# A change to a kernel

A Trainium2 kernel in raw Bass. Each change is traced through the code before it is run; then its result is given, and at the end why.

## The inputs

From the reference program:

~~~python
D_MODEL = 1024
BATCH = 1
SEQ = 512
DEPTH = 1
GRID_W = 64
CTX_LEN = 256
N_MIXERS = 2
N_CONV_LAYERS = (DEPTH + N_MIXERS - 1) // N_MIXERS
N_DELTA_LAYERS = DEPTH // N_MIXERS
CONV_WIDTH = 31
DN_HEADS = 8
DN_HEAD_DIM = D_MODEL // DN_HEADS
DN_SHORT_CONV = 5
DN_CHUNK = 64
N_DIRS = 2
DN_QKV = 3 * D_MODEL
DN_IN = 4 * D_MODEL + 2 * N_DIRS * DN_HEADS
FFN_HIDDEN = 4 * D_MODEL
EPS = 1e-6
DEPTH_2 = 2
N_DIFF_HEADS = 6
DIFF_HEAD_DIM = 64
DIFF_V_DIM = 2 * DIFF_HEAD_DIM
N_FOURIER_GROUPS = 4
FOURIER_GROUP_DIM = 64
ATTN_QK_W = N_DIFF_HEADS * 2 * DIFF_HEAD_DIM
ATTN_V_W = N_DIFF_HEADS * DIFF_V_DIM
FOURIER_W = N_FOURIER_GROUPS * FOURIER_GROUP_DIM
EVEN_IN_W = 2 * ATTN_QK_W + ATTN_V_W + FOURIER_W
EVEN_MIX_W = ATTN_V_W + FOURIER_W
CONV_K = 3
N_EXPERTS = 16
EC_CAPACITY_FACTOR = 2
D_EXPERT = 1024
ROPE_BASE = 10000.0
Q_BLOCK = 128
N_EVEN = (DEPTH_2 + 1) // 2
N_ODD = DEPTH_2 // 2
_drawn_inputs = setup_inputs
def setup_inputs(seed=0):
    out = dict(first_inputs(seed))
    for name, value in second_inputs(seed + 1).items():
        if name != "x":
            out[name + "_2"] = value
    return out
def setup_inputs(seed=0):
    import zlib
    import numpy as np
    out = dict(_drawn_inputs(seed))
    spreads = {}
    factors = {'norm1_g': 8.0,
     'norm2_g': 4.751,
     'conv_b_pw1': 8.0,
     'conv_b_dw': 6.403,
     'conv_ln_g': 8.0,
     'conv_ln_b': 8.0,
     'conv_b_pw2': 6.919,
     'norm_mix_2': 4.344,
     'norm_ffn_2': 5.709,
     'attn_q_norm_2': 8.0,
     'attn_k_norm_2': 8.0,
     'lam_q2_2': 3.125,
     'lam_k2_2': 2.686,
     'attn_subln_2': 8.0}
    for name, (base, spread) in spreads.items():
        noise = np.random.default_rng([zlib.crc32(name.encode()), seed]).standard_normal(out[name].shape)
        drawn = base * np.exp(spread * noise) if base else spread * noise
        out[name] = __import__('jax').numpy.asarray(drawn.astype(out[name].dtype))
    for name, factor in factors.items():
        out[name] = (out[name] * factor).astype(out[name].dtype)
    return out
~~~

## The kernel

This version passes the check below. Parts that the changes do not touch are left out, as marked.

~~~python
from contextlib import ExitStack
import numpy as np
import concourse.bass as bass
from concourse import mybir
F32 = mybir.dt.float32
ALU = mybir.AluOpType
ACT = mybir.ActivationFunctionType
AX = mybir.AxisListType
P = 128
D = 1024
DT = D // P
N = 512
# ... lines 13 to 20 left out
SHIFTS = 4
ROUNDS = (TAPS + SHIFTS - 1) // SHIFTS
# ... lines 23 to 27 left out
E = 16
CAP = 2 * N // E
PAIRS = E // 2
H = N // 2
# ... lines 32 to 75 left out
        at, w = KCOL[name]
# ... lines 77 to 92 left out
    put("stack", np.tile(np.eye(32), (SHIFTS, 1)))
# ... lines 94 to 101 left out
def block_kernel(nc, A, out):
    def blk(w, r0, c0):
        return w[r0:r0 + D, c0:c0 + N].rearrange("(k p) n -> p k n", p=P)
# ... lines 105 to 112 left out
    def add(src, release, slot=None):
        n = len(stream)
        stream.append((src, n % RING if slot is None else slot))
        owner_release.append(release)
        return n
    def add_mod(rnd):
        a, part = divmod(rnd, 3)
# ... lines 120 to 135 left out
                       ("tile_done", T_PW1[2 * b + 1] + 2))
# ... lines 137 to 141 left out
    for half in range(2):
# ... lines 143 to 153 left out
                release = ("tile_done", T_W2[half] + 4 * nh + 3) if kq else ("w2_half", 2 * half + nh + 1)
# ... lines 155 to 177 left out
    T_WO = tiles(["dve"] * 8)
# ... lines 179 to 181 left out
    T_U = []
    UNITS = [(part, half) for half in range(2) for part in (1, 2, 0)]
# ... lines 184 to 190 left out
    add_route(0)
    for part, half in UNITS:
        T_U.append(tiles(["dve", "act" if part == 1 else "dve", "dve", "dve"]))
# ... lines 194 to 200 stand in the diff
    MOE_BLOCKS = 12 * PAIRS
    loads = [0] * RING
    landed_at = []
# ... lines 204 to 206 left out
    for n, (src, slot) in enumerate(stream):
# ... lines 208 to 221 left out
    with ExitStack() as ctx:
        def sb(name, shape, dt=F32):
            return ctx.enter_context(nc.sbuf_tensor(name, shape, dt))
        S = {}
# ... lines 226 to 228 left out
        psum = ctx.enter_context(nc.psum_tensor("psum", [P, 8, 512], F32))
        STAT, MISC = 6, 7
        SCATTER = (6, 7, 4)
        ring = sb("ring", [P, RING * BLK])
        xT = sb("xT", [P, DT, N])
        hT = sb("hT", [P, DT, N])
        arena = sb("arena", [P, 12288])
# ... lines 236 to 238 left out
        mod_rows = sb("mod_rows", [P, N])
        mod_raw = sb("mod_raw", [P, 9, 2, 16])
        modv = sb("modv", [P, 4, 48])
        gain = sb("gain", [P, 8, DT])
        gain1 = sb("gain1", [P, DT])
        sq = sb("sq", [P, 2, N])
        rms = sb("rms", [P, N])
        rstd = sb("rstd", [P, N])
        tmp = sb("tmp", [P, 2, N])
# ... lines 248 to 253 left out
        qk_ms = sb("qk_ms", [P, 15, 8])
# ... lines 255 to 263 left out
        def const(name):
            at, w = KCOL[name]
            return K[:, at:at + w]
# ... lines 267 to 279 left out
        def carve(base, at, *shape):
            n = int(np.prod(shape))
            v = base[:, at:at + n]
            if len(shape) == 2:
                v = v.rearrange("p (a b) -> p a b", a=shape[0])
            if len(shape) == 3:
                v = v.rearrange("p (a b c) -> p a b c", a=shape[0], b=shape[1])
            return v
        rw_gain = lam_in[:, :, :].rearrange("p a b -> p (a b)").rearrange("p (l k e) -> p l k e", l=2, k=DT)
# ... lines 289 to 311 left out
        feature_w = carve(ntok, 0, DT, 2)
        x_ms, x_rms, x_inv = (carve(ntok, 16 + 8 * m, 2, NT) for m in range(3))
        c_ms, c_rms, c_inv = (ntok[:, 40 + 2 * m:42 + 2 * m] for m in range(3))
        x_sum = [carve(arena, 10240 + N * m, N) for m in range(2)]
        x_sq = [sq[:, 0, :], sq[:, 1, :], tmp[:, 0, :], tmp[:, 1, :], carve(arena, 11264, N), carve(arena, 11776, N)]
# ... lines 317 to 329 left out
        in_m1, in_u2 = carve(rms, 0, 2, H), carve(rstd, 0, 2, H)
# ... lines 331 to 341 left out
        o_inv = carve(arena, 9728, HEADS * P)
        o_parts = ((0, HEADS - 1), (HEADS - 1, HEADS))
        sum_sq = ntok[:, 16:40]
        zpad = carve(arena, 0, 4, N + 2)
        mixed = carve(arena, 4 * (N + 2), DT, N)
        m1_sb, u2_sb, u3_sb = (carve(arena, 6152 + N * m, 2, H) for m in range(3))
        wsum = [carve(arena, 8192 + 1024 * m, 4, H) for m in range(4)]
# ... lines 349 to 354 stand in the diff
        gselT = carve(arena, 6144, N)
        sil = carve(arena, 6656, 2, N)
        act_e = carve(arena, 7680, 2, N)
        aeT = carve(arena, 8704, DT, P)
        y_sb = carve(arena, 9728, D)
        hot = carve(arena, 10752, NT, 2, CAP)
        left = carve(arena, 11776, N)[0:E, :]
# ... lines 362 to 366 left out
        for name in (
            "vec_in", "taps_in", "x_in", "ctx_in", "const_in", "const_rest", "small_in", "stored",
            "tile_done", "act_free", "dve_free", "act_link", "dve_link", "pool_link", "pads_zero",
            "tap_pad", "taps_ready", "c_silu", "mod_part", "w2_half", "mod_row",
            "mod_row_sb", "mod_turned", "mod_raw_ready", "mod_ready",
            "sq_ready", "sq_used", "rms_ready", "scaled", "h_ready",
# ... lines 373 to 387 stand in the diff
        def emptied(t0):
            return lambda j: (FREE[tile_free[t0 + j][0]], tile_free[t0 + j][1])
        def moe_added(layer, j):
            return S["acc_added"], 8 * (PAIRS * (layer + 1) - 1) + j + 2
        def score_banks(b):
            return 3 * b
        def score_set(b):
            return psum[:, 3 * b:3 * b + 3, :].rearrange("p a b -> p (a b)").rearrange("p (c k) -> p c k", c=2)
        def w_quarter(slot, r, c):
            return slot_ap(slot)[:, 4 * r:4 * r + 4, H * c:H * c + H]
# ... lines 398 to 407 left out
        def bank_pair(t):
            return psum[:, t % 6, :].rearrange("p (i n) -> p i n", i=2)
# ... lines 410 to 415 left out
        BATCHES = [(0, 2), (2, 4), (4, 5), (5, 9), (9, 11), (11, 15)]
# ... lines 417 to 426 left out
        def arrived(eng, n):
            slot, value = landed_at[n]
            eng.wait_ge(landed[slot], value)
            return slot_like(slot, stream[n][0])
        NORM1, LN, NORM2, FFN0, MIX1, FFN1 = range(6)
        MIX0 = "mix0"
        BIASED = {NORM1: 0, LN: 1, MIX0: 2}
# ... lines 434 to 440 stand in the diff
        def rows(eng, dst, src, landing="vec_in"):
            eng.dma_start(dst, src).then_inc(S[landing], 16)
        block = ctx.enter_context(nc.Block())
        @block.sync
        def _(sp):
            def load(n):
                src, slot = stream[n]
                if prev_of[n] is not None:
                    name, value = owner_release[prev_of[n]]
                    sp.wait_ge(S[name], value)
                if isinstance(src, list):
                    for m, dst in enumerate(slot_like(slot, src)):
                        sp.dma_start(dst, src[m]).then_inc(landed[slot], 16)
                else:
                    sp.dma_start(slot_like(slot, src), src).then_inc(landed[slot], 16)
            def load_experts(layer):
                def given_back(m):
                    for e in range(2):
                        own = [n for n in range(FIRST if layer == 0 else SECOND)
                               if stream[n][1] == (s0 + 2 * m + e) % RING][-1]
                        name, value = owner_release[own]
# ... lines 462 to 475 left out
                def load_half(i, m, w, half, name, value, step=0, alone=None):
                    for e in range(2):
                        sp.wait_ge(S[name], value + step * e)
# ... lines 479 to 485 left out
                def load_piece(i, m, w, half, k0, k1, done):
                    for e in range(2):
                        slot = (s0 + 2 * m + e) % RING
                        src = w[2 * i + e:2 * i + e + 1, :, half, k0 * D:k1 * D]
                        sp.dma_start(ring[:, slot * BLK + k0 * D:slot * BLK + k1 * D], src.rearrange("e p n -> p (e n)"))\
                            .then_inc(S[done] if done else landed[slot], 16)
                first, last = PAIRS * layer, PAIRS * (layer + 1) - 1
                given_back(0)
                load_half(0, 0, gate, 0, "up_done", 2 * first + 1)
                given_back(1)
# ... lines 496 to 502 stand in the diff
                load_gate_alone(1)
                sp.wait_ge(S["gate_done"], 2 * first + 2)
                src = down[1:2, :, 0, :]
                slot = (s0 + 9) % RING
                sp.dma_start(ring[:, slot * BLK:(slot + 1) * BLK], src.rearrange("e p n -> p (e n)"))\
# ... lines 508 to 574 left out
        def _(pool):
            link_n = [0]
            def link(ins):
                link_n[0] += 1
                ins.then_inc(S["pool_link"], 1)
                pool.wait_ge(S["pool_link"], link_n[0])
# ... lines 581 to 606 left out
                        pool.tensor_tensor(rms[:, :], sq[:, 0, :], sq[:, 1, :], ALU.add).then_inc(S["sq_used"], 2)
                    else:
                        pool.tensor_tensor(rms[:, :], rms[:, :], sq[:, g % 2, :], ALU.add).then_inc(S["sq_used"], 1)
# ... lines 610 to 622 left out
            pool.tensor_copy(feature_w[:, :, 0], const("ones_d")[:, 0:DT]).then_inc(S["feature_w"], 1)
            pool.tensor_tensor(feature_w[:, :, 1], final_g, final_g, ALU.mult).then_inc(S["feature_w"], 1)
            pool.wait_ge(S["feature_w"], 2)
            pool.tensor_tensor(feature_w[:, :, 1], feature_w[:, :, 1], feature_w[:, :, 0], ALU.mult).then_inc(S["feature_w"], 1)
            stack = const("stack").unsqueeze(1).unsqueeze(1).to_broadcast([P, ROUNDS, SHIFTS, 32])
# ... lines 628 to 631 left out
                    pool.wait_ge(S["tile_done"], T_CV[PE_CONV[m - 2]] + 1)
# ... lines 633 to 664 left out
                pool.tensor_tensor(rw_gain[:, layer, :, :], rw[:, layer, :, :], g, ALU.mult).then_inc(S["router_gain"], 1)
# ... lines 666 to 672 left out
                    pool.tensor_tensor(x_sum[c], x_sum[c], x_sq[2 * m - 2 + c], ALU.add).then_inc(S["x_sq_used"], 1)
# ... lines 674 to 696 left out
        def _(act):
# ... lines 698 to 708 left out
            for m, name in enumerate(("attn_q_norm_2", "attn_k_norm_2")):
                for half in range(2):
                    rows(act, vec_rows[120 + m:121 + m, 1, half * HD:(half + 1) * HD], A[name])
            rows(act, vec_rows[122:123, 1, :], A["attn_subln_2"])
            link_n = [0]
            def link(ins):
# ... lines 715 to 723 stand in the diff
                    act.activation(sq[:, g % 2, 0:width], src[:, j, :], ACT.Square).then_inc(S["sq_ready"], 1)
            def root(n, width=N):
                act.wait_ge(S["sq_used"], DT * n + DT)
                if n:
                    act.wait_ge(S["scaled"], DT * SCALES[n])
                act.activation(rms[:, 0:width], psum[:, STAT, 0:width], ACT.Sqrt, bias=eps[:, 0:1])\
                    .then_inc(S["rms_ready"], 1)
            def late_squares(ready):
                for j in range(SUMMED[MIX1], DT):
                    act.wait_ge(*ready(j))
                    act.activation(late_sq[j - SUMMED[MIX1]], xT[:, j, :], ACT.Square).then_inc(S["late_sq"], 1)
            def token_root(n):
                if n == NORM2:
                    act.wait_ge(S["sq_used"], DT * NORM2 + DT)
                else:
                    act.wait_ge(S["n_ms"], 1)
                act.activation(n_tok[:, 0, :], psum[:, STAT, 0:NT], ACT.Sqrt, bias=eps[:, 0:1])\
                    .then_inc(S["rms_ready"], 1)
# ... lines 742 to 774 left out
                    act.wait_ge(S["tile_done"], t + 1)
# ... lines 776 to 792 left out
                act.wait_ge(S["tile_done"], t + 1)
# ... lines 794 to 816 left out
                act.wait_ge(S["tile_done"], t + 1)
# ... lines 818 to 855 left out
                    act.wait_ge(S["tile_done"], t + 2)
# ... lines 857 to 887 left out
            act.wait_ge(S["tile_done"], T_W1[1] + 16)
# ... lines 889 to 911 left out
                act.wait_ge(S["tile_done"], T_C + m + 1)
# ... lines 913 to 926 left out
                act.wait_ge(S["tile_done"], t + 1)
# ... lines 928 to 931 left out
            def qk_root(m):
                lo, hi = BATCHES[m]
# ... lines 934 to 983 left out
                act.wait_ge(S["tile_done"], T_IC[3] + t + 1)
# ... lines 985 to 988 left out
            act.wait_ge(S["tile_done"], T_IU[3] + 2)
# ... lines 990 to 995 left out
                        act.wait_ge(S["tile_done"], T_F1 + 3)
# ... lines 997 to 999 left out
                    act.wait_ge(S["tile_done"], t + 1)
# ... lines 1001 to 1030 left out
            def heads_root(part):
                lo, hi = o_parts[part]
# ... lines 1033 to 1050 left out
            def logit_parts(layer):
                act.wait_ge(S["logit_parts"], layer + 1)
                act.activation(tmp[:, 0, :], psum[:, MISC, :], ACT.Copy).then_inc(S["logit_parts_sb"], 1)
            squares(FFN0, xT, emptied(T_WO), js=range(DT - 1))
# ... lines 1055 to 1061 stand in the diff
                act.activation(aff[:, :, :], logits[:, :, :], ACT.Exp).then_inc(S["soft_exp"], 1)
                for m, t in enumerate(T_H[layer]):
                    half, tt = divmod(m, NT)
                    act.wait_ge(S["tile_done"], t + 1)
# ... lines 1066 to 1068 left out
            def experts(layer):
# ... lines 1070 to 1091 left out
                first = PAIRS * layer
# ... lines 1093 to 1106 left out
            experts(0)
            squares(MIX1, xT, lambda j: moe_added(0, j), js=range(SUMMED[MIX1]))
            late_squares(lambda j: moe_added(0, j))
# ... lines 1110 to 1129 stand in the diff
        def _(pe):
            def begin(t):
                if t >= 6:
                    e, v = tile_free[t - 6]
                    pe.wait_ge(FREE[e], v)
                return psum[:, t % 6, :]
            def dense(t, w, col, src, kts, width=N, start=True, stop=True, ready=None):
                bank = psum[:, t % 6, :]
                for k in range(kts):
                    if ready is not None:
                        pe.wait_ge(*(ready(k) if callable(ready) else (S[ready[0]], ready[1] + k + 1)))
                    ins = pe.matmul(bank[:, 0:width], w[:, k, col:col + P], src(k), start=start and k == 0,
                                    stop=stop and k == kts - 1)
                return ins
# ... lines 1144 to 1150 left out
                ins.then_inc(S["tile_done"], 1)
# ... lines 1152 to 1160 left out
            def token_sums(src, start, stop):
                for tt in range(NT):
                    ins = pe.matmul(psum[:, STAT, tt:tt + 1], src[:, tt * P:(tt + 1) * P], const("ones_d")[:, 0:1],
                                    start=start and tt == 0, stop=stop, skip_group_check=True)
                return ins
            def token_stat(n, part):
                g = DT * n + DT - 1 - (DT - SUMMED[MIX1] if n > MIX1 else 0)
                if part == 0:
                    pe.wait_ge(S["rms_ready"], n)
                    pe.wait_ge(S["sq_used"], g)
                    token_sums(rms[:, :], True, False)
                else:
                    pe.wait_ge(S["sq_ready"], g + 1)
                    token_sums(sq[:, g % 2, :], False, True).then_inc(S["sq_used"], 1)
            def late_stat():
                pe.wait_ge(S["rms_ready"], MIX1)
# ... lines 1177 to 1179 left out
                pe.wait_ge(S["sq_used"], DT * MIX1 + SUMMED[MIX1])
                token_sums(rms[:, :], False, True).then_inc(S["n_ms"], 1)
            def token_widen(n):
                pe.wait_ge(S["n_inv"], IN_HALVES[n] + 1)
                for tt in range(NT):
                    ins = pe.matmul(psum[:, (MISC, STAT)[tt // 2], tt * P:(tt + 1) * P],
                                    n_tok[:, 1, tt:tt + 1].to_broadcast([P, P]), ident,
                                    start=True, stop=True, skip_group_check=True)
                    if tt % 2:
                        ins.then_inc(S["n_wide"], 1)
            def raw_logits(layer, js):
                if js[0] == 0:
# ... lines 1192 to 1220 stand in the diff
                    at = psum[:, STAT, 2 * tt:2 * tt + 2]
                    if tile is None:
                        ins = pe.matmul(at[:, w:w + 1], src[:, tt * P:(tt + 1) * P], const("ones_d")[:, 0:1],
                                        start=w == 0 and m == 0, stop=False, skip_group_check=True)
                    else:
                        ins = pe.matmul(at, src[:, P * m:P * m + P], feature_w[:, tile, :], start=False, stop=last,
                                        skip_group_check=True)
                return ins
            def x_widen(which):
# ... lines 1230 to 1233 left out
                ins.then_inc(S["x_wide"], 1)
            def router_shift(layer):
# ... lines 1236 to 1287 left out
            def pw1(j):
                w = arrived(pe, B_PW1[j // 2])
                for m in range(2):
                    t = T_PW1[j] + m
                    begin(t)
                    dense(t, w[m], (j % 2) * P, lambda k: hT[:, k, :], DT,
                          ready=("h_ready", 0) if j == 0 and m == 0 else None).then_inc(S["tile_done"], 1)
            def conv(j):
# ... lines 1296 to 1301 left out
                for g in range(ROUNDS):
                    for c in range(SHIFTS):
                        ins = pe.matmul(bank[32 * c:32 * c + 32, :, :], taps[m % 2][:, g, c, :],
                                        u[:, c, :, SHIFTS * g:SHIFTS * g + SEG], start=g == 0, stop=g == ROUNDS - 1,
                                        skip_group_check=True)
                ins.then_inc(S["tile_done"], 1)
# ... lines 1308 to 1337 left out
            for j in range(DT):
# ... lines 1339 to 1343 left out
                dense(t, w, (j % 4) * P, lambda k: hT[:, k, :], DT,
                      ready=("h_ready", 8) if j == 0 else None).then_inc(S["tile_done"], 1)
# ... lines 1346 to 1348 left out
            def product(t, w, src, first=False, ready=None):
                for i in range(2):
                    for k in range(4):
                        if ready is not None and i == 0:
                            pe.wait_ge(S["half_ready"], 16 * IN_HALVES[ready] + k + 1)
                        ins = pe.matmul(psum[:, t % 6, H * i:H * i + H], w[:, k, P * i:P * i + P], src[:, k, :],
                                        start=first and i == 0 and k == 0, stop=True, skip_group_check=True)
                return ins
# ... lines 1357 to 1378 left out
                product(t, s2, t2[0], True).then_inc(S["tile_done"], 1)
# ... lines 1380 to 1387 left out
                product(t + 1, w_quarter(slot, 1, 0), hT[:, 4:8, 0:H]).then_inc(S["tile_done"], 1)
# ... lines 1389 to 1392 left out
                product(t + 2, w_quarter(slot, 1, 1), t4[0]).then_inc(S["tile_done"], 1)
                after(at + 5)
                pe.wait_ge(S["mlp_read"], 2 * unit + 2)
                product(t + 3, s4, hT[:, 4:8, H:N]).then_inc(S["tile_done"], 1)
# ... lines 1397 to 1422 left out
                        ins.then_inc(S["tile_done"], 1)
# ... lines 1424 to 1436 left out
                        ins.then_inc(S["tile_done"], 1)
# ... lines 1438 to 1442 left out
                    product(t + 2, w_quarter(slots[kq], 1, 1), t4[kq]).then_inc(S["tile_done" if kq else "w2_half"], 1)
# ... lines 1444 to 1446 left out
                    product(t + 3, sums[kq][2], hid_quarter(kq, 1, 1)).then_inc(S["tile_done" if kq else "mlp_part"], 1)
# ... lines 1448 to 1472 left out
                ins.then_inc(S["tile_done"], 1)
# ... lines 1474 to 1504 left out
                        by_tokens(t + m, own, w).then_inc(S["tile_done"], 1)
                if b == 1:
                    ins.then_inc(S["tile_done"], 1)
# ... lines 1508 to 1525 left out
                in_product(t, in_h[1], s2, True).then_inc(S["tile_done"], 1)
# ... lines 1527 to 1532 left out
                in_product(t + 1, hT[:, 4:8, 0:H], w_quarter(slot, 1, 0)).then_inc(S["tile_done"], 1)
# ... lines 1534 to 1536 left out
                in_product(t + 2, in_h[3], w_quarter(slot, 1, 1)).then_inc(S["tile_done"], 1)
# ... lines 1538 to 1540 left out
                in_product(t + 3, hT[:, 4:8, H:N], s4).then_inc(S["tile_done"], 1)
# ... lines 1542 to 1549 left out
                ins.then_inc(S["tile_done"], 1)
# ... lines 1551 to 1554 left out
                ins.then_inc(S["tile_done"], 1)
# ... lines 1556 to 1562 left out
                ins.then_inc(S["tile_done"], 1)
# ... lines 1564 to 1566 left out
                by_tokens(T_Q + tt, hT[:, :, tt * P:(tt + 1) * P], w).then_inc(S["tile_done"], 1)
# ... lines 1568 to 1583 left out
                ins.then_inc(S["tile_done"], 1)
# ... lines 1585 to 1600 left out
                ins.then_inc(S["tile_done"], 1)
# ... lines 1602 to 1678 left out
                    ins.then_inc(S["tile_done"], 1)
# ... lines 1680 to 1716 left out
            def route(layer):
                for m in range(8):
                    if m == 2:
                        turn_tile(T_AFF[layer], [(aff[:, tt, :], P) for tt in range(NT)],
                                  ready=(S["aff_ready"], layer + 1))
# ... lines 1722 to 1738 left out
                ins.then_inc(S["tile_done"], 1)
            def experts(layer):
# ... lines 1741 to 1840 left out
                first = PAIRS * layer
# ... lines 1842 to 1866 left out
            route(0)
            experts(0)
            pe.wait_ge(*moe_added(0, DT - 2))
# ... lines 1870 to 1922 stand in the diff
                half, tt = divmod(m, NT)
                if tt == 0:
                    pe.wait_ge(*moe_added(1, (5, 7)[half]))
                turn_tile(T_OUT + m, [(xT[:, 4 * half + j, tt * P:(tt + 1) * P], P) for j in range(4)])
        @block.vector
        def _(dve):
            link_n = [0]
            def link(ins):
                link_n[0] += 1
                ins.then_inc(S["dve_link"], 1)
                dve.wait_ge(S["dve_link"], link_n[0])
            def scale(n, src, dst, gains, width=N, made=0):
                if n:
                    dve.wait_ge(S["scaled"], DT * SCALES[n])
                dve.wait_ge(S["rms_ready"], n + 1)
# ... lines 1938 to 1974 left out
            def add_to_x(t, g, j):
                dve.wait_ge(S["tile_done"], t + 1)
                dve.scalar_tensor_tensor(out=xT[:, j, :], in0=psum[:, t % 6, :], scalar=g[:, j:j + 1],
                                         in1=xT[:, j, :], op0=ALU.mult, op1=ALU.add).then_inc(FREE["dve"], 1)
# ... lines 1979 to 1982 left out
                dve.wait_ge(S["tile_done"], T_X + j + 1)
                dve.tensor_copy(xT[:, j, :], psum[:, (T_X + j) % 6, :]).then_inc(FREE["dve"], 1)
            dve.wait_ge(S["tile_done"], T_V + 1)
# ... lines 1986 to 1995 left out
                    dve.wait_ge(S["tile_done"], T_CV[PE_CONV[m - 2]] + 1)
# ... lines 1997 to 2023 left out
            dve.wait_ge(S["tile_done"], T_TAPS + 1)
# ... lines 2025 to 2128 left out
                dve.wait_ge(S["tile_done"], t + 1)
# ... lines 2130 to 2148 left out
                dve.wait_ge(S["tile_done"], t + 3)
                dve.tensor_tensor(hid[:, 4 * v + 2:4 * v + 4, 0:H], um, bank_pair(t + 2), ALU.add).then_inc(FREE["dve"], 1)
                mod_steps(7 if unit == 0 else 2)
                dve.wait_ge(S["tile_done"], t + 4)
# ... lines 2153 to 2173 left out
                dve.wait_ge(S["tile_done"], t + 1)
# ... lines 2175 to 2190 left out
                dve.wait_ge(S["tile_done"], t + 2)
# ... lines 2192 to 2194 left out
                dve.wait_ge(S["tile_done"], t + 3)
# ... lines 2196 to 2213 left out
                dve.wait_ge(S["tile_done"], t + 4)
# ... lines 2215 to 2222 left out
            dve.tensor_scalar(x_ms[:, 1, :], means[:, 0, :], EPS, None, ALU.add).then_inc(S["x_ms_sb"], 1)
# ... lines 2224 to 2240 left out
                dve.tensor_tensor(s1, w_quarter(slot, 0, 1), w_quarter(slot, 1, 1), ALU.add).then_inc(S["in_wsum"], 1)
                dve.wait_ge(S["in_wsum"], 4 * u + 1)
                dve.tensor_tensor(s2, s1, w_quarter(slot, 0, 0), ALU.subtract).then_inc(S["in_wsum"], 1)
                dve.wait_ge(S["in_wsum"], 4 * u + 2)
                dve.tensor_tensor(s4, w_quarter(slot, 1, 0), s2, ALU.subtract).then_inc(S["in_wsum"], 1)
            def in_w_difference(b):
                u, slot = b - 1, stream[B_IN[b]][1]
                dve.wait_ge(S["tile_done"], T_IU[b])
# ... lines 2249 to 2253 left out
                dve.tensor_tensor(in_h[0], b12, b11, ALU.subtract).then_inc(S["in_hsum"], 1)
# ... lines 2255 to 2462 left out
            def experts(layer):
# ... lines 2464 to 2502 left out
                first = PAIRS * layer
# ... lines 2504 to 2526 left out
            def w_sums(u):
                slot = stream[FIRST + u][1]
                arrived(dve, FIRST + u)
                s1, s2, s4 = (wsum[(3 * u + m) % 4] for m in range(3))
                a11, a12, a21, a22 = (w_quarter(slot, r, c) for r, c in ((0, 0), (1, 0), (0, 1), (1, 1)))
                dve.tensor_tensor(s1, a21, a22, ALU.add).then_inc(S["wsum_ready"], 1)
                dve.tensor_tensor(a21, a11, a21, ALU.subtract).then_inc(S["wsum_ready"], 1)
                dve.wait_ge(S["wsum_ready"], 4 * u + 1)
                dve.tensor_tensor(s2, s1, a11, ALU.subtract).then_inc(S["wsum_ready"], 1)
                dve.wait_ge(S["wsum_ready"], 4 * u + 3)
                dve.tensor_tensor(s4, a12, s2, ALU.subtract).then_inc(S["wsum_ready"], 1)
            def h_sums():
                b11, b21 = hT[:, 0:4, 0:H], hT[:, 4:8, 0:H]
                b12, b22 = hT[:, 0:4, H:N], hT[:, 4:8, H:N]
# ... lines 2541 to 2562 left out
            def unit_out(u):
# ... lines 2564 to 2569 left out
                dve.wait_ge(S["m1_copied"], u + 1)
                dve.tensor_tensor(u2_sb, m1_sb, bank_pair(t), ALU.add).then_inc(FREE["dve"], 1)
                dve.wait_ge(FREE["dve"], tile_free[t][1])
                dve.wait_ge(S["part_done"], 3 * u + 3)
                dve.tensor_tensor(u3_sb, u2_sb, bank_pair(t + 2), ALU.add).then_inc(S["part_read"], 1)
                dve.wait_ge(S["part_read"], 2 * u + 1)
                z22 = z[:, 2:4, H:N]
                dve.tensor_tensor(z22 if part == 1 else u3_sb, u3_sb, bank_pair(t + 3), ALU.add)\
                    .then_inc(S["part_read"], 1)
# ... lines 2579 to 2586 stand in the diff
                    fold(z11, bank_pair(t + 1)).then_inc(FREE["dve"], 1)
                dve.wait_ge(S["tile_done"], t + 3)
                dve.tensor_tensor(z21 if part == 1 else u3_sb, u2_sb, bank_pair(t + 2), ALU.add).then_inc(FREE["dve"], 1)
                if part != 1:
                    dve.wait_ge(FREE["dve"], tile_free[t + 2][1])
                    link(fold(z21, u3_sb))
                dve.wait_ge(S["tile_done"], t + 4)
                dve.tensor_tensor(z12 if part == 1 else u2_sb, u2_sb, bank_pair(t + 3), ALU.add).then_inc(FREE["dve"], 1)
                dve.wait_ge(FREE["dve"], tile_free[t + 3][1])
                if part != 1:
                    ins = fold(z12, u2_sb)
                    if part == 0:
                        ins.then_inc(S["mixed_ready"], 1)
                        dve.wait_ge(S["mixed_ready"], half + 1)
                    else:
# ... lines 2602 to 2604 left out
                        dve.nop().then_inc(S["conv3_done"], 1)
                else:
                    dve.wait_ge(FREE["act"], tile_free[t + 1][1])
            link(dve.memset(zpad[:, :, 0:1], 0.0))
            link(dve.memset(zpad[:, :, N + 1:N + 2], 0.0))
            w_sums(0)
            token_inverse(MIX1)
# ... lines 2612 to 2619 stand in the diff
                half, tt = divmod(m, NT)
                t = T_OUT + m
                dve.wait_ge(S["tile_done"], t + 1)
# ... lines 2623 to 2643 left out
~~~

## The check

Each version is built for the chip and then run in the instruction-level simulator with its race detector on. The run must end, and the outputs must be finite and agree with the reference within bounds. A version can fail by a data race, a semaphore race, a deadlock, NaN or inf, wrong values, a read of memory that it has not written, or a refusal by the build. The simulator fills memory that was never written with NaN and refuses most reads of bytes that still belong to an earlier tile. The race detector takes semaphore waits and drains, with what follows from them, as order. Queue order serves between TensorE's matmuls and transposes, except in the row-tile case below; on another engine it does not order a compute instruction's write after an earlier compute instruction's read, whatever the distance. It also counts as data races, when nothing orders them, two engines on one PSUM bank and 32-partition quadrant, reads included; two matmuls from different row tiles of one tiling mode into one bank and quadrant; and two Pool instructions in which different Q7 cores both read or both write the same 16 partitions, the cores being counted from each operand's start partition. A wait on an engine's compute instruction covers its earlier compute instructions. Most reads of SBUF or PSUM bytes last written under another tensor's name are refused, padding included.

## Change 1, to the kernel above

~~~diff
--- before.py
+++ after.py
@@ -194,7 +194,8 @@
         add(blk(A["conv_w_in_2"][0], 0, part * D + half * N), ("tile_done", T_U[-1] + 4))
     T_OO = tiles(["dve"] * 8)
     for b in range(2):
-        add(blk(A["conv_w_out_2"][0], 0, b * N), ("tile_done", T_OO + 4 * b + 4))
+        add(blk(A["conv_w_out_2"][0], 0, b * N), ("tile_done", T_OO + 4 * b + 3))
+        T_U.append(T_OO + 4 * b)
     add_route(1)
     T_OUT = tiles(["dve"] * 8)
     SECOND = len(stream)
@@ -349,6 +350,10 @@
         hsum1, hsum2 = (x[:, :, :].rearrange("p a b -> p (a b)").rearrange("p (k n) -> p k n", k=4) for x in (sq, tmp))
         hsum4 = carve(K, KCOL["cos"][0], 4, H)
         hsum3 = hT[:, 0:4, H:N]
+        msum1, msum2 = (carve(arena, 1024 * m, 4, H) for m in range(2))
+        msum3 = mixed[:, 0:4, H:N]
+        late_out = [mod_rows[:, :], rstd[:, :], tmp[:, 1, :], sq[:, 0, :]]
+        LATE = ((2, H), (0, 0), (2, 0), (0, H))
         h_tok = carve(arena, 0, NT, D)
         xsT = carve(arena, 4096, DT, P)
         gsel = carve(arena, 5632, NT, 2, CAP)
@@ -373,15 +378,15 @@
             "n_ms", "n_inv", "n_wide", "half_scaled", "half_ready", "late_sq",
             "u_base", "u_ready", "u_spread", "u_own", "conv_done", "mean_done", "mean_sb", "centered",
             "x_pw2", "gains", "hid_ready", "mlp_wsum", "mlp_wsum4", "mlp_tsum", "mlp_part", "mlp_m1", "mlp_read",
-            "x_mlp", "rope_tab", "f_folded", "feature_w", "x_sq", "x_sq_used", "x_ms", "x_ms_sb", "x_rms", "x_inv", "x_wide", "x_scaled", "c_ms", "c_rms", "c_inv", "ctx_scaled", "ctx_ready", "lam_sum", "lam_exp",
-            "in_hsum", "in_wsum", "in_part", "in_m1", "in_read", "qk_raw", "qk_sq", "qk_ms", "qk_root", "qk_inv", "qk_scaled", "qk_turn", "qk_roped", "qk_turned", "qk_done",
+            "x_mlp", "rope_tab", "f_folded", "feature_w", "x_sq", "x_sq_used", "x_ms", "x_ms_sb", "x_rms", "x_inv", "x_wide", "x_scaled", "c_ms", "c_rms", "c_inv", "ctx_scaled", "lam_sum", "lam_exp",
+            "in_hsum", "in_wsum", "in_part", "in_m1", "in_read", "qk_raw", "qk_sq", "qk_ms", "qk_root", "qk_inv", "qk_roped", "qk_turned", "qk_done",
             "scores", "score_half", "neg_max", "probs", "sum_sq", "attn_ready", "attn_turned", "aT_sb", "pv_done", "o_in", "o_stat", "o_ms",
             "o_rms", "o_inv", "o_wide", "o_ready",
-            "router_gain", "affine_in", "router_shift", "logit_parts", "logit_parts_sb", "shift_sb", "logits_ready", "soft_exp", "aff_ready", "pos_ready", "left_ready", "left_turned", "chosen",
+            "router_gain", "affine_in", "router_shift", "logit_parts", "logit_parts_sb", "shift_sb", "logits_ready", "soft_exp", "aff_ready", "left_ready", "left_turned", "chosen",
             "hot_ready", "gsel_ready", "gathered", "xs_act", "xs_dve", "gselT_done", "gselT_sb",
             "gate_half", "up_half", "down_half", "down_first", "down_second", "gate_done", "up_done", "down_done", "sil_ready", "a_ready", "aT_done", "aT_act", "aT_dve",
             "y_act", "y_dve", "scattered", "acc_added",
-            "hsum_ready", "wsum_ready", "part_done", "m1_copied", "part_read", "conv3_done", "mixed_ready",
+            "hsum_ready", "wsum_ready", "part_done", "m1_copied", "part_read", "msum_ready", "x_out", "late_out", "late_used", "conv3_done", "mixed_ready",
         ):
             sem(name)
         FREE = {"act": S["act_free"], "dve": S["dve_free"]}
@@ -434,7 +439,7 @@
         SCALES = {NORM1: 0, LN: 1, NORM2: 2, MIX0: 2, FFN0: 3, MIX1: 3, FFN1: 3}
         IN_HALVES = {NORM2: 0, MIX1: 1}
         HALF_ORDER = [(j, half) for js, half in ((0, 0), (0, 1), (4, 1), (4, 0)) for j in range(js, js + 4)]
-        SUMMED = {NORM2: DT - 1, FFN0: DT - 1, MIX1: 5, FFN1: DT - 1}
+        SUMMED = {NORM2: DT - 1, FFN0: DT - 1, MIX1: 5, FFN1: 4}
         ROUTED = (FFN0, FFN1)
         ROUTE_GAIN = (4, 6)
         ROUTE_MOD = (1, 3)
@@ -496,7 +501,7 @@
                 load_half(0, 1, gate, 1, "down_half", first + 1)
                 given_back(2)
                 load_half(0, 2, up, 0, "down_done", 2 * first + 1)
-                sp.wait_ge(S["tile_done"], (T_U[-1] if layer else T_WO + 4) + 4)
+                sp.wait_ge(S["tile_done"], (T_U[len(UNITS) - 1] if layer else T_WO + 4) + 4)
                 load_down_alone(0)
                 load_half(0, 3, up, 1, "gate_half", 2 * first + 1, 1)
                 sp.wait_ge(S["gate_done"], 2 * first + 1)
@@ -715,9 +720,9 @@
                 link_n[0] += 1
                 ins.then_inc(S["act_link"], 1)
                 act.wait_ge(S["act_link"], link_n[0])
-            def squares(n, src, ready, width=N, js=range(DT)):
+            def squares(n, src, ready, width=N, js=range(DT), order=None):
                 for j in js:
-                    g = DT * n + j - (DT - SUMMED[MIX1] if n > MIX1 else 0)
+                    g = DT * n + (j if order is None else order) - (DT - SUMMED[MIX1] if n > MIX1 else 0)
                     act.wait_ge(*ready(j))
                     if g >= 2:
                         act.wait_ge(S["sq_used"], g - 1)
@@ -1055,7 +1060,10 @@
             logit_parts(0)
             squares(FFN0, xT, emptied(T_WO), js=[DT - 1])
             def softmax(layer):
-                act.wait_ge(S["sq_used"], DT * ROUTED[layer] + DT - (DT - SUMMED[MIX1] if layer else 0))
+                if layer:
+                    act.wait_ge(S["late_used"], 1)
+                else:
+                    act.wait_ge(S["sq_used"], DT * FFN0 + DT)
                 act.activation(tok[:, 0, :], psum[:, STAT, 0:NT], ACT.Sqrt, bias=eps[:, 0:1]).then_inc(S["rms_ready"], 1)
                 act.activation(tok[:, 2, 0:1], one[:, 0:1], ACT.Exp)
                 act.wait_ge(S["logits_ready"], layer + 1)
@@ -1110,20 +1118,29 @@
             token_root(MIX1)
             act.wait_ge(S["mod_ready"], 9)
             shift_halves(MIX1, modv[:, 3, 0:8])
-            for u, (part, half) in enumerate(UNITS):
-                t = T_U[u]
+            for u, t in enumerate(T_U):
+                part, half = UNITS[u] if u < len(UNITS) else (None, None)
                 act.wait_ge(S["part_done"], 3 * u + 1)
                 if u:
                     act.wait_ge(*emptied(T_U[u - 1])(0))
+                if u >= len(UNITS):
+                    act.wait_ge(S["part_read"], 2 * u)
                 act.activation(m1_sb, bank_pair(t + 1), ACT.Copy).then_inc(S["m1_copied"], 1)
+                if u == len(UNITS) + 1:
+                    for at, j in enumerate((2, 3, 0, 1)):
+                        squares(FFN1, xT, lambda j: (S["x_out"], 3 + (j < 2)), js=[j], order=at)
                 if part == 1:
                     act.wait_ge(S["tile_done"], t + 2)
                     if half:
                         act.wait_ge(S["conv3_done"], 1)
                     act.activation(zpad[:, 0:2, 1:1 + H], bank_pair(t + 1), ACT.Copy).then_inc(FREE["act"], 1)
-            squares(FFN1, xT, emptied(T_OO), js=range(DT - 1))
+            for m, (tile, lo) in enumerate(LATE):
+                act.wait_ge(S["x_out"], 5 + m)
+                if m == 3:
+                    act.wait_ge(S["sq_used"], DT * FFN1 + 4 - (DT - SUMMED[MIX1]))
+                act.activation(late_out[m].rearrange("p (i n) -> p i n", i=2), xT[:, 4 + tile:6 + tile, lo:lo + H],
+                               ACT.Square).then_inc(S["late_out"], 1)
             logit_parts(1)
-            squares(FFN1, xT, emptied(T_OO), js=[DT - 1])
             softmax(1)
             experts(1)
         @block.tensor
@@ -1192,29 +1209,37 @@
                     pe.wait_ge(S["router_gain"], layer + 1)
                     if layer == 0:
                         pe.wait_ge(S["o_ready"], HEADS)
-                pe.wait_ge(*emptied((T_WO, T_OO)[layer])(js[-1]))
+                if layer:
+                    pe.wait_ge(S["x_out"], 4 if js[0] == 0 else 7)
+                else:
+                    pe.wait_ge(*emptied(T_WO)(js[-1]))
                 for j in js:
                     q = j % 4
                     ins = pe.matmul(psum[32 * q:32 * q + E, MISC, :], rw_gain[:, layer, j, :], xT[:, j, :],
                                     start=j < 4, stop=j >= 3, skip_group_check=True)
-                if js[-1] == DT - 2:
+                if js[0]:
                     ins.then_inc(S["logit_parts"], 1)
             def join_logits(layer, part):
                 t = T_LG[layer]
+                first = part == layer
+                if first:
+                    begin(t)
                 if part == 0:
-                    begin(t)
                     pe.wait_ge(S["logit_parts_sb"], layer + 1)
+                elif layer:
+                    pe.wait_ge(S["x_out"], 8)
                 else:
-                    pe.wait_ge(*emptied((T_WO, T_OO)[layer])(DT - 1))
+                    pe.wait_ge(*emptied(T_WO)(DT - 1))
                 for tt in range(NT):
                     at = psum[:, t % 6, tt * E:(tt + 1) * E]
                     if part == 0:
-                        ins = pe.matmul(at, tmp[:, 0, tt * P:(tt + 1) * P], const("stack")[:, 0:E], start=tt == 0,
-                                        stop=False, skip_group_check=True)
+                        ins = pe.matmul(at, tmp[:, 0, tt * P:(tt + 1) * P], const("stack")[:, 0:E], start=first and tt == 0,
+                                        stop=not first, skip_group_check=True)
                     else:
-                        ins = pe.matmul(at, xT[:, DT - 1, tt * P:(tt + 1) * P], rw_gain[:, layer, DT - 1, :],
-                                        start=False, stop=True, skip_group_check=True)
-                if part:
+                        for j in ((4, 5) if layer else (DT - 1,)):
+                            ins = pe.matmul(at, xT[:, j, tt * P:(tt + 1) * P], rw_gain[:, layer, j, :],
+                                            start=first and (tt, j) == (0, 4), stop=not first, skip_group_check=True)
+                if not first:
                     ins.then_inc(S["tile_done"], 1)
             def x_stat(src, tile, tts, w, last=False):
                 for m, tt in enumerate(tts):
@@ -1870,53 +1895,73 @@
             late_stat()
             token_widen(MIX1)
             oo = FIRST
-            def mixed_at(k):
-                return S["mixed_ready"], k // 4 + 1
-            for u in range(len(UNITS)):
-                t = T_U[u]
+            def late_squares_sum(m):
+                tile, lo = LATE[m]
+                pe.wait_ge(S["late_out"], m + 1)
+                for i in range(2):
+                    for tt in range(2):
+                        at = lo // P + tt
+                        ins = pe.matmul(psum[:, STAT, at:at + 1], late_out[m][:, H * i + P * tt:H * i + P * tt + P],
+                                        const("ones_d")[:, 0:1], start=False, stop=True, skip_group_check=True)
+                return ins
+            for u, t in enumerate(T_U):
                 slot = stream[oo + u][1]
+                out = u >= len(UNITS)
+                src = mixed if out else hT
+                h1, h2, h3, h4 = (msum1, msum2, msum3, hsum4) if out else (hsum1, hsum2, hsum3, hsum4)
                 arrived(pe, oo + u)
                 begin(t + 1)
-                product(t + 1, w_quarter(slot, 0, 0), hT[:, 0:4, 0:H], True, MIX1 if u == 0 else None)\
+                if u == len(UNITS):
+                    pe.wait_ge(S["mixed_ready"], 1)
+                product(t + 1, w_quarter(slot, 0, 0), src[:, 0:4, 0:H], True, MIX1 if u == 0 else None)\
                     .then_inc(S["part_done"], 1)
                 begin(t + 3)
                 if u == 0:
                     pe.wait_ge(S["hsum_ready"], 1)
+                if u == len(UNITS):
+                    pe.wait_ge(S["msum_ready"], 1)
                 pe.wait_ge(S["wsum_ready"], 4 * u + 1)
-                product(t + 3, wsum[3 * u % 4], hsum1, True).then_inc(S["part_done"], 1)
+                product(t + 3, wsum[3 * u % 4], h1, True).then_inc(S["part_done"], 1)
                 begin(t)
                 if u == 0:
                     pe.wait_ge(S["hsum_ready"], 2)
+                if u == len(UNITS):
+                    pe.wait_ge(S["msum_ready"], 2)
                 pe.wait_ge(S["wsum_ready"], 4 * u + 3)
-                product(t, wsum[(3 * u + 1) % 4], hsum2, True).then_inc(S["tile_done"], 1)
+                product(t, wsum[(3 * u + 1) % 4], h2, True).then_inc(S["tile_done"], 1)
                 begin(t + 2)
                 if u == 0:
                     pe.wait_ge(S["hsum_ready"], 3)
-                product(t + 2, w_quarter(slot, 0, 1), hsum3, True).then_inc(S["part_done"], 1)
+                if u == len(UNITS):
+                    pe.wait_ge(S["msum_ready"], 3)
+                product(t + 2, w_quarter(slot, 0, 1), h3, True).then_inc(S["part_done"], 1)
+                if u == len(UNITS) + 1:
+                    raw_logits(1, (0, 1, 2, 3))
                 pe.wait_ge(S["m1_copied"], u + 1)
                 if u == 0:
                     pe.wait_ge(S["half_ready"], 32)
-                product(t + 1, w_quarter(slot, 1, 0), hT[:, 4:8, 0:H]).then_inc(S["tile_done"], 1)
+                if u == len(UNITS):
+                    pe.wait_ge(S["mixed_ready"], 2)
+                product(t + 1, w_quarter(slot, 1, 0), src[:, 4:8, 0:H]).then_inc(S["tile_done"], 1)
                 pe.wait_ge(S["part_read"], 2 * u + 1)
                 if u == 0:
                     pe.wait_ge(S["hsum_ready"], 4)
-                product(t + 2, w_quarter(slot, 1, 1), hsum4).then_inc(S["tile_done"], 1)
+                if u == len(UNITS):
+                    pe.wait_ge(S["msum_ready"], 4)
+                product(t + 2, w_quarter(slot, 1, 1), h4).then_inc(S["tile_done"], 1)
                 pe.wait_ge(S["wsum_ready"], 4 * u + 4)
                 pe.wait_ge(S["part_read"], 2 * u + 2)
-                product(t + 3, wsum[(3 * u + 2) % 4], hT[:, 4:8, H:N]).then_inc(S["tile_done"], 1)
-            for j in range(DT):
-                t = T_OO + j
-                begin(t)
-                w = arrived(pe, oo + 6 + j // 4)
-                dense(t, w, (j % 4) * P, lambda k: mixed[:, k, :], DT,
-                      ready=mixed_at if j == 0 else None).then_inc(S["tile_done"], 1)
-                if j == 5:
-                    raw_logits(1, (0, 1, 2, 3))
-            raw_logits(1, (4, 5, 6))
-            token_stat(FFN1, 0)
+                product(t + 3, wsum[(3 * u + 2) % 4], src[:, 4:8, H:N]).then_inc(S["tile_done"], 1)
+            pe.wait_ge(S["rms_ready"], FFN1)
+            pe.wait_ge(S["sq_used"], DT * FFN1 + 4 - (DT - SUMMED[MIX1]))
+            token_sums(rms[:, :], True, False)
+            late_squares_sum(0)
+            late_squares_sum(1)
+            raw_logits(1, (6, 7))
+            late_squares_sum(2)
+            join_logits(1, 1)
+            late_squares_sum(3).then_inc(S["late_used"], 1)
             join_logits(1, 0)
-            join_logits(1, 1)
-            token_stat(FFN1, 1)
             route(1)
             experts(1)
             for m in range(8):
@@ -2579,8 +2624,9 @@
                 dve.wait_ge(S["part_read"], 2 * u + 2)
                 if part != 1:
                     link(fold(z22, u3_sb))
-                if u + 1 < len(UNITS):
-                    w_sums(u + 1)
+                w_sums(u + 1)
+                if u + 1 == len(UNITS):
+                    dve.tensor_tensor(msum1, mixed[:, 0:4, H:N], mixed[:, 0:4, 0:H], ALU.subtract).then_inc(S["msum_ready"], 1)
                 z11, z21, z12 = z[:, 0:2, 0:H], z[:, 2:4, 0:H], z[:, 0:2, H:N]
                 if part != 1:
                     dve.wait_ge(S["tile_done"], t + 2)
@@ -2612,8 +2658,52 @@
             h_sums()
             for u in range(len(UNITS)):
                 unit_out(u)
-            for j in range(DT):
-                add_to_x(T_OO + j, modv[:, 3, 16:24], j)
+            def out_sums():
+                b21, b12, b22 = mixed[:, 4:8, 0:H], mixed[:, 0:4, H:N], mixed[:, 4:8, H:N]
+                dve.wait_ge(S["msum_ready"], 1)
+                dve.tensor_tensor(msum2, b22, msum1, ALU.subtract).then_inc(S["msum_ready"], 1)
+                dve.tensor_tensor(msum3, b22, b12, ALU.subtract).then_inc(S["msum_ready"], 1)
+                dve.wait_ge(S["msum_ready"], 2)
+                dve.tensor_tensor(hsum4, b21, msum2, ALU.subtract).then_inc(S["msum_ready"], 1)
+            def out_to_x(value, at, lo, done=None, freed=None):
+                for i in range(2):
+                    j = at + i
+                    ins = dve.scalar_tensor_tensor(out=xT[:, j, lo:lo + H], in0=value[:, i, :], scalar=modv[:, 3, 16 + j:17 + j],
+                                                   in1=xT[:, j, lo:lo + H], op0=ALU.mult, op1=ALU.add)
+                    if i == 0 and freed is None:
+                        continue
+                    if i and done:
+                        ins.then_inc(S["x_out"], 1)
+                    else:
+                        link(ins)
+                if freed is not None:
+                    dve.nop().then_inc(FREE["dve"], 1)
+            def out_unit(b):
+                u, t = len(UNITS) + b, T_OO + 4 * b
+                dve.wait_ge(S["tile_done"], t + 1)
+                dve.wait_ge(S["m1_copied"], u + 1)
+                dve.tensor_tensor(u2_sb, m1_sb, bank_pair(t), ALU.add).then_inc(FREE["dve"], 1)
+                dve.wait_ge(*emptied(t)(0))
+                out_to_x(u2_sb, 4 * b, H)
+                dve.wait_ge(S["part_done"], 3 * u + 3)
+                dve.tensor_tensor(u3_sb, u2_sb, bank_pair(t + 2), ALU.add).then_inc(S["part_read"], 1)
+                dve.wait_ge(S["part_read"], 2 * u + 1)
+                dve.tensor_tensor(u3_sb, u3_sb, bank_pair(t + 3), ALU.add).then_inc(S["part_read"], 1)
+                dve.wait_ge(S["part_read"], 2 * u + 2)
+                out_to_x(u3_sb, 4 * b + 2, H, True)
+                if b == 0:
+                    w_sums(u + 1)
+                dve.wait_ge(S["tile_done"], t + 2)
+                out_to_x(bank_pair(t + 1), 4 * b, 0, True, True)
+                dve.wait_ge(S["tile_done"], t + 3)
+                dve.tensor_tensor(u3_sb, u2_sb, bank_pair(t + 2), ALU.add).then_inc(FREE["dve"], 1)
+                dve.wait_ge(*emptied(t + 2)(0))
+                out_to_x(u3_sb, 4 * b + 2, 0, True)
+                dve.wait_ge(S["tile_done"], t + 4)
+                out_to_x(bank_pair(t + 3), 4 * b, H, True, True)
+            out_sums()
+            for b in range(2):
+                out_unit(b)
             route_all(1)
             experts(1)
             for m in range(8):
~~~

### Trace

1. The hunks, in order.
- Stream: the `conv_w_out_2` blocks are released at `T_OO + 4b + 3`; `T_U` gains `T_OO` and `T_OO+4`.
- New views: `msum1`, `msum2` (arena 0..2048), `msum3` in `mixed`, `late_out` (mod_rows, rstd, tmp[1], sq[0]), `LATE`.
- Semaphores: four removed (`ctx_ready`, `qk_scaled`, `qk_turn`, `pos_ready`), four added (`msum_ready`, `x_out`, `late_out`, `late_used`).
- `SUMMED[FFN1]` goes from 7 to 4.
- SP: the wait index becomes `T_U[len(UNITS)-1]`.
- ACT: `squares` takes `order`; `softmax(1)` waits on `late_used`; the m1 loop runs 8 units; late squares follow.
- PE: `raw_logits` and `join_logits` wait on `x_out`; units 6 and 7 become Strassen products on `mixed`; `late_squares_sum` writes STAT.
- DVE: `w_sums` runs up to 7; `out_sums`, `out_to_x` and `out_unit` replace `add_to_x`.

2. Release of the ring slot. With t = T_OO+4b, `tile_done` reaches t+1, t+2, t+3, t+4 on the products into t, t+1, t+2, t+3. The last PE read of the slot is `w_quarter(slot, 1, 1)` into t+2, giving t+3; the final product reads `wsum`. Is the DVE read of the slot in `s4 = a12 - s2` covered? `w_sums(u)` is issued before `out_unit`'s `u3_sb` add, whose `part_read` 2u+1 PE awaits before that product, and a wait on a DVE instruction covers its earlier ones. The release is safe. `T_U[5]` equals the old `T_U[-1]`.

3. `msum1`/`msum2` overlay `zpad` (0..2056); `mixed` starts at 2056. UNITS ends (1,1), (2,1), (0,1). `msum1` is written inside unit 5 after `link(fold(z22, ...))`. It reads `mixed[:, 0:4]`, finished in unit 2 under `mixed_ready` 1. Who last reads `zpad`? The convolution after unit 4 sits in the left-out lines near `conv3_done`, and `fold` and `z` are also left out, so the answer is not printed. If part 0 folds into `mixed`, as `mixed_ready` suggests, the link orders the write.

4. `out_sums`. `msum_ready` counts msum1=1, msum2=2, msum3=3, hsum4=4, matching the PE waits. `msum3` overwrites `b12`, read by `msum1`; the wait for 1 covers that. PE reads only `mixed[:, 0:4, 0:H]` from that tile range before 3. `hsum4` was read by PE in unit 5's product t+2, and `unit_out(5)` waits `tile_done` t+4. Closed by that wait.

5. Algebra. u2 = m1 + bank t; C12 = u2 + bank(t+3). The new code adds g·u2 to `xT[4b:4b+2, H:N]`, then g·bank(t+3) at the end. Does bank t+3 hold only the last product? `z12 = u2_sb + bank_pair(t+3)` in the old unit requires that, and the PE sequence is unchanged: `first=True` on later banks clears only their own bits, so the line that makes the last product overwrite is not printed. The Trainium skill, PSUM — Partial Sum Buffer, says a matmul without `first_mm` adds where the bit is set. So the bank holds m5 + m4' and bank t+2 holds m7 + m3'. With u2 = m1+m6, C12 = u2+m5+m3 and C21 = u2+m7−m4, which is what accumulation yields. The question about overwriting was misplaced; the values agree. C22 = u2+m7+m5 goes to tiles 4b+2, H; C11 to 4b, 0; C21 to 4b+2, 0.

6. `x_out` counts: per b, (4b+2,H), (4b,0), (4b+2,0), (4b,H). In each `done` call `i=1` increments. Tiles 2,3 are complete at 3, tiles 0,1 at 4, matching `3 + (j < 2)`. `LATE` = (2,H), (0,0), (2,0), (0,H) matches 5..8. Tiles 6,7 are complete at 7, tiles 4,5 at 8, as `raw_logits` and `join_logits` wait.

7. `out_to_x(..., True, True)`. i=0 goes to `link`; i=1 takes `ins.then_inc(S["x_out"], 1)` with no wait after it; then `dve.nop().then_inc(FREE["dve"], 1)`. The same skill page warns that a nop is a sequencer instruction whose increment can fire while earlier engine work is in flight. The i=1 instruction reads `bank_pair(t+1)[:, 1]` unlinked. Two questions follow.
- Increment order: before it, `FREE["dve"]` was incremented on engine instructions and awaited by `emptied(t)(0)` or `emptied(t+2)(0)`, so the nop's count is ordered after the previous one. After the t+1 nop the next increment comes later in the queue. Counts stay four per unit.
- Bank reuse: `begin(t')` waits on `tile_free[t'-6]`. Bank T_OO+1 is reused by T_OO+7, which is unit 7's `begin(t + 3)`, followed by a `start=True` matmul.

8. What has PE waited on at that point? For u=7: `begin(t+1)` frees T_OO−1; `begin(t+3)` waits on the nop's count; `wsum_ready` 29 comes from `w_sums(7)`, issued in `out_unit(0)` before `out_to_x(bank_pair(t + 1), ...)`. None of these is on or after the i=1 read, unless the nop counts as covering it. The `x_out` 4 wait arrives only in `raw_logits`, after product t+2. `begin(t)` for T_OO+4 frees T_OO−2, older. So the PE write into bank (T_OO+1)%6 is ordered after the DVE read only through the nop, which signals dispatch, not completion. The nop in the old code follows a link. Two engines touch one bank and quadrant without order: a PSUM conflict. Bank T_OO+3 has the same pattern against T_OO+9, the second tile after the block; PE waits `x_out` 8 long before for b=1, and 4 for b=0, so only this first case is open.

9. Remaining DVE neighbours. `out_to_x(u2_sb, 4b, H)`: i=0 unlinked, i=1 linked, covering both. `out_to_x(u3_sb, ..., True)` reads `u3_sb` with no DVE wait on `x_out`; the later write of `u3_sb` follows the link inside the t+1 call, which covers. After the second `u3_sb` read the link in the t+3 call covers unit 7's write. `u2_sb` is rewritten in unit 7 after `emptied(t+2)`.

10. Squares. g = 40+at−3 = 37..40, continuing after MIX1's 32..36; the wait 41 matches. `sq` was `hsum1`, last read in unit 5; ACT has waited `part_done` 22. The Pool's summing loop over `SUMMED` is left out. `late_out[3]` = sq[0] was read for g=40; the wait for 41 covers it. `tmp[1]` and `rstd` have older readers.

11. MISC: `raw_logits(1,(0..3))` starts each quadrant; (6,7) add to quadrants 2,3; 4 and 5 join directly, with `start` at (0,4). For layer 0, `if js[0]` fires on (4,5,6). STAT is read after `late_used`. Does deadlock arise? ACT's squares await `x_out` 3,4 after m1 copy 8; these come from unit 6, which needs nothing later from ACT. No cycle.

12. Weighing. Values, counts and releases close. The open item is step 8: unit 7's matmul into bank (T_OO+1)%6 against the unlinked DVE read, guarded by a nop increment alone. It exists on every schedule, and is expected to be reported as a data race before any output is compared. A semaphore race on `dve_free` is the lesser possibility.

Verdict before the run: it fails with a data race (chance of passing: 24 in 100).

### Result

The version failed with a data race.

~~~text
PsumBankConflict: PSUM bank conflict (core 0): PE WRITE(psum) and the earlier DVE READ(psum) both use PSUM bank 1, partitions 0-31, and nothing orders them: the earlier instruction is DVE instruction #1243 and engine PE is only synchronized with DVE instructions through #1242.
Prior Instruction I-9320 : DVE TensorScalarPtr wait:S[dve_link]>=429 out=[dt.float32@xT_set+512:[[4096, 128], [1, 256]]] in=[dt.float32@psum_set+768:[[4096, 128], [1, 256]], dt.float32@modv_set+161:[[192, 128], [1, 1]], dt.float32@xT_set+512:[[4096, 128], [1, 256]]] op0=AluOpType.mult reverse0=False op1=AluOpType.add reverse1=False apply_transpose=False is_tensor_scalar_addr=False is_scalar_tensor_tensor=True is_tensor_tensor_scan=False negate_second_output=False  update:S[x_out]++1
Current Instruction I-6191 :  PE Matmult wait:S[wsum_ready]>=29 out=[dt.float32@psum_set+512:[[4096, 128], [1, 256]]] in=[dt.float32@arena_set:[[12288, 128], [1, 256]], dt.float32@arena_set+9216:[[12288, 128], [1, 128]]] start_tensor_calc=True stop_tensor_calc=True tile_size=(128, 128) tile_position=(0, 0) 
~~~

## Trying a fix

Step 8 found it: DVE #1243 is the i = 1 read of bank 1 that updates `x_out`, the PE write waits `wsum_ready` 29, and the nop's `dve_free` count carries PE only through #1242. The nop must follow a wait on that read, in both freeing calls.

~~~diff
--- before.py
+++ after.py
@@ -2678,4 +2678,5 @@
                         link(ins)
                 if freed is not None:
+                    dve.wait_ge(S["x_out"], freed)
                     dve.nop().then_inc(FREE["dve"], 1)
             def out_unit(b):
@@ -2695,5 +2696,5 @@
                     w_sums(u + 1)
                 dve.wait_ge(S["tile_done"], t + 2)
-                out_to_x(bank_pair(t + 1), 4 * b, 0, True, True)
+                out_to_x(bank_pair(t + 1), 4 * b, 0, True, 4 * b + 2)
                 dve.wait_ge(S["tile_done"], t + 3)
                 dve.tensor_tensor(u3_sb, u2_sb, bank_pair(t + 2), ALU.add).then_inc(FREE["dve"], 1)
@@ -2701,5 +2702,5 @@
                 out_to_x(u3_sb, 4 * b + 2, 0, True)
                 dve.wait_ge(S["tile_done"], t + 4)
-                out_to_x(bank_pair(t + 3), 4 * b, H, True, True)
+                out_to_x(bank_pair(t + 3), 4 * b, H, True, 4 * b + 4)
             out_sums()
             for b in range(2):
~~~

Each unit raises `x_out` four times, the freeing calls being second and fourth, so the waits are 4b + 2 and 4b + 4, each met by the read just issued. No total changes and no cycle appears. The remaining risk is a second fault behind this one, in the left-out Pool sums, the last readers of `zpad`, or the reused `mod_rows` and `rstd`. Passing is the likelier outcome. Chance of passing: 77 in 100.

The patched version passed the check.

The pass confirms that a wait for the `x_out` count of the i = 1 read, placed before the nop, closes the conflict; the patched version was not run on a chip. The patch cures the fault and keeps the whole change. It also holds the DVE queue until each of the four i = 1 reads in the freeing calls has completed. The try's "must", in both freeing calls, is stricter than the fault needs. Only the first freeing call of unit 6 was open. By step 8, whose tile numbers after `T_OO + 7` rest on left-out lines, the PE waits for `x_out` 4 and 8 cover the other reads before their banks are reused. No run tested the `4 * b + 4` wait alone, and no other nop that raises `FREE["dve"]` is printed.

## Why change 1 failed

The rule that decides the case is from the Trainium skill, PSUM — Partial Sum Buffer: an increment on a trailing nop can fire once the earlier instructions are dispatched, and is no completion signal. The starting kernel was protected because `add_to_x` carried `FREE["dve"]` on the reading instruction.

A chip would be harmed if the two overlap (not run): by the same page, a TensorE write beside a VectorE read on one bank and quadrant raises `PSUM_COLLISION` and mostly gives the reader wrong data, even at disjoint columns.

The trace in hindsight. Steps 7 and 8 decided it.

Step 5 is false at "the old unit requires that": bank t+3 accumulates two products, as the step then corrected, and there is no line that makes the last product overwrite. Its labels m4' and m3' are also swapped: bank t+3 gains m3 (`wsum` on `src[:, 4:8, H:N]`) and bank t+2 gains −m4 (`w_quarter(slot, 1, 1)` on `hsum4`), as its formulas for C12 and C21 have it.

Left-out lines carried step 3 (`fold`, readers of `zpad`), step 8's "The nop in the old code follows a link", the Pool loop in step 10, and "(4,5,6)" in step 11.

The patched version leaves the release, overlays, algebra and square counts as they were, so its pass closes the conclusions of steps 2 to 5, 10 and 11 in the simulator. The semaphore race on `dve_free` that step 12 held possible was reported in neither run; the patched version keeps the nop, behind a wait.

To carry over. When a change releases a PSUM bank through `nop().then_inc(...)`, check that the engine has waited for the completion of its last read of that bank before the nop. If it has not, list the waits of the next engine to use the bank, up to that use, and see whether any covers that read.
